# A change to a kernel

A Trainium2 kernel in raw Bass. Each change is traced through the code before it is run; then its result is given, and at the end why.

## The inputs

From the reference program:

~~~python
D_MODEL = 1024
BATCH = 1
SEQ = 1024
DEPTH = 1
DEC_BATCH = 8
DEC_SEQ = 1
PAST_LEN = 8192
PAGE_SIZE = 128
LRU_W = D_MODEL
LRU_HEADS = 16
LRU_BLOCK = LRU_W // LRU_HEADS
LRU_C = 8.0
CONV_W = 4
SSD_INNER = D_MODEL
SSD_HEADS = 16
SSD_HEAD_DIM = SSD_INNER // SSD_HEADS
SSD_GROUPS = 2
SSD_STATE = 128
SSD_CHUNK = 128
SSD_CONV_DIM = SSD_INNER + 2 * SSD_GROUPS * SSD_STATE
MIX_W = LRU_W + SSD_INNER
IN_COLS = 2 * LRU_W + SSD_INNER + SSD_CONV_DIM + SSD_HEADS
SPLITS = (LRU_W, 2 * LRU_W, 2 * LRU_W + SSD_INNER, 2 * LRU_W + SSD_INNER + SSD_CONV_DIM)
N_EXPERT_GROUPS = 4
EXPERTS_PER_GROUP = 8
N_EXPERTS = N_EXPERT_GROUPS * EXPERTS_PER_GROUP
TOP_K = 2
D_FF_EXPERT = D_MODEL // 2
MOE_BLOCK = 128
N_MOD = 6
LN_EPS = 1e-5
RMS_EPS = 1e-6
kernel_name = 'hymba_rglru_ssd_hmoe_step'
~~~

The reference program's inputs, by name, type and shape:

~~~text
x_prompt: float32 [1, 1024, 1024]
x_sample: float32 [8, 1, 1024]
c_prompt: float32 [1, 1024]
c_sample: float32 [8, 1024]
state_lru_conv: float32 [1, 8, 3, 1024]
state_lru_h: float32 [1, 8, 1024]
state_ssd_conv: float32 [1, 8, 3, 1536]
state_ssd: float32 [1, 8, 16, 64, 128]
w_ada: float32 [1, 1024, 6144]
b_ada: float32 [1, 6144]
w_in: float32 [1, 1024, 4624]
lru_conv_w: float32 [1, 4, 1024]
lru_conv_b: float32 [1, 1024]
lru_wa: float32 [1, 16, 64, 64]
lru_ba: float32 [1, 16, 64]
lru_wx: float32 [1, 16, 64, 64]
lru_bx: float32 [1, 16, 64]
lru_lambda: float32 [1, 1024]
lru_norm_g: float32 [1, 1024]
ssd_conv_w: float32 [1, 4, 1536]
ssd_conv_b: float32 [1, 1536]
ssd_dt_bias: float32 [1, 16]
ssd_a_log: float32 [1, 16]
ssd_d: float32 [1, 16]
ssd_norm_g: float32 [1, 1024]
w_out: float32 [1, 2048, 1024]
ln1_g: float32 [1, 1024]
ln1_b: float32 [1, 1024]
w_rg: float32 [1, 1024, 4]
b_rg: float32 [1, 4]
w_re: float32 [1, 1024, 32]
b_re: float32 [1, 32]
w_gate: float32 [1, 32, 1024, 512]
w_up: float32 [1, 32, 1024, 512]
w_down: float32 [1, 32, 512, 1024]
ln2_g: float32 [1, 1024]
ln2_b: float32 [1, 1024]
~~~

## The kernel

This version passes the check below. Parts that the changes do not touch are left out, as marked.

~~~python
from contextlib import ExitStack
import numpy as np
import concourse.bass as bass
from concourse import mybir
F32 = mybir.dt.float32
F32R = mybir.dt.float32r
I32 = mybir.dt.int32
U32 = mybir.dt.uint32
ALU = mybir.AluOpType
ACT = mybir.ActivationFunctionType
AX = mybir.AxisListType
P = 128
# ... lines 13 to 25 left out
NE = 32
# ... lines 27 to 29 left out
CAP = 32
NOV = 64
# ... lines 32 to 42 left out
    def __init__(self, eng, sem, base=0):
        self.eng, self.sem, self.base, self.n = eng, sem, base, 0
# ... lines 45 to 48 left out
def build_step(nc, x_prompt, x_sample, c_prompt, c_sample, state_lru_conv, state_lru_h, state_ssd_conv,
# ... lines 50 to 59 left out
    with ctx:
        NTT = NT + 1
        NBLK = NE + NOV + 8
        NO_TOKEN = 4096
        QW = P // CAP
        DQ = D // QW
# ... lines 66 to 81 left out
        qidx = sb("qidx", [P, NBLK])
# ... lines 83 to 186 left out
        itmp = at(47400, NBLK).bitcast(I32)
# ... lines 188 to 190 left out
        def sem(name):
            s = nc.alloc_semaphore(name)
            in_first.append(s)
            return s
# ... lines 195 to 308 left out
        vector_once = sem("vector_once")
# ... lines 310 to 320 left out
        with nc.Block() as block:
            @block.sync
            def _(sp):
                sp.dma_start(cin[0:1, :], c_prompt).then_inc(c_loaded, 16)
                sp.dma_start(cin[1:9, :], c_sample).then_inc(c_loaded, 16)
                def load_w(col, b):
                    sp.dma_start(wsl[b], win_t[:, :, bass.ds(col, P)]).then_inc(w_loaded[b], 16)
# ... lines 328 to 426 left out
            def _(gp):
# ... lines 428 to 461 left out
                gp.iota(itmp[:, 0:NBLK], pattern=[[1, NBLK]], base=0, channel_multiplier=0).then_inc(gc, 1)
                gp.iota(tokid, pattern=[[QW * P, NTT]], base=0, channel_multiplier=QW).then_inc(gc, 1)
                step.n += 2
                gp.wait_ge(gc, step.n)
                step(gp.tensor_scalar(tokv[:, :], tokid, -float(QW * NO_TOKEN), None, ALU.add))
# ... lines 467 to 469 left out
                step(gp.tensor_scalar(tokS[:, 1, :], tokv[:, :], float(QW * (SEQ + DEC)), None, ALU.add))
                step(gp.affine_select(out=tokS[:, 1, :], in_=tokS[:, 1, :], compare_op=ALU.is_ge, fill=0.0,
                                      base=SEQ + DEC - 1, pattern=[[-P, NTT]], channel_multiplier=-1))
                gp.tensor_scalar(desc[:, :], itmp[:, 0:EG], -1.0, float(EG), ALU.mult, ALU.add).then_inc(gpsimd_once, 1)
# ... lines 474 to 478 left out
                with gp.Fori(0, 4) as i:
                    for b in range(2):
                        gp.wait_ge(xo_ready[b], i + 1)
                        gp.dma_start(x_d[bass.ds(i * 2 + b, 1), :, :].rearrange("a p t -> (a p) t"),
                                     xo[b]).then_inc(xo_stored[b], 16)
                        gp.wait_ge(xo_stored[b], i * 16 + 16)
                        gp.sem_inc(pool_gate, 1)
# ... lines 486 to 567 left out
            def _(act):
# ... lines 569 to 589 left out
                def conv_tile(b, r, t):
# ... lines 591 to 603 left out
                    act.activation(cso[:, bass.ds(t + KT, 1), 0:3].rearrange("p a k -> p (a k)"),
                                   xb2[b][:, SEQ:SEQ + 3], ACT.Copy).then_inc(al, 1)
                    act.activation(cso[:, bass.ds(t + KT, 1), 3:27].rearrange("p a (r k) -> p (a r) k", k=3),
# ... lines 607 to 955 left out
            def _(ve):
# ... lines 957 to 1060 left out
                def conv_tile(b, r, t, out):
                    ve.tensor_copy(cur2[b][:, :], PT2[:, bass.ds(t, 1), :].rearrange("p a c -> p (a c)"))\
# ... lines 1063 to 1090 left out
                with ve.Fori(0, 2) as i:
                    for b in range(2):
                        w_low(b, i + 5)
                        conv_tile(b, i + 4, i * 2 + (8 + b),
                                  BC[:, bass.ds(i * 2 + b, 1), :].rearrange("p a t -> p (a t)"))
# ... lines 1096 to 1254 left out
        nc.clear_and_free_semaphores(in_first)
        nc.all_engine_barrier()
        first.close()
        sb("second_place", [P, 18432 + 11520])
        rs = [sb(f"rs{b}", [P, 2]) for b in range(2)]
        sel = sb("sel", [P, 2, DEC])
        wr = sb("wr", [P, KT, 36])
        brb = sb("brb", [P, 36])
        Lg = sb("Lg", [P, NTT, 36])
        gat = sb("gat", [P, 2, NTT])
        gsm = sb("gsm", [P, 12, NTT])
        rowidx = sb("rowidx", [P, P])
        slot_step = sb("slot_step", [P, NE])
        down_step = sb("down_step", [P, NE])
        fixed = sb("fixed", [P, NE])
        rank_at = sb("rank_at", [P, NE])
        lane = sb("lane", [P, 2])
        lane_int = sb("lane_int", [P, 2], I32)
        unit_of = sb("unit_of", [P, 4])
        icur = [sb(f"icur{b}", [P, 1], I32) for b in range(2)]
        scur = [sb(f"scur{b}", [P, 1], I32) for b in range(2)]
        mv2 = [sb(f"mv2{b}", [P, 2]) for b in range(2)]
        sd2 = [sb(f"sd2{b}", [P, 2]) for b in range(2)]
        def at2(off, *dims, parts=P):
            return at(off, *dims, parts=parts, base=arena2)
        def at4(off, *dims, parts=P):
            return at(off, *dims, parts=parts, base=big_end)
        ySs = at4(3072, 2 * KT, 32)
        ysum = at4(4096, 2, P)
        rowint = at4(4480, P).bitcast(I32)
        V, vT, O = at2(0, D), at2(1024, KT, P), at2(2048, D)
        R0 = 3072
        gate1, ln1g, ln1b, sc2, sh2 = [at2(R0 + 1024 * i, D) for i in range(5)]
        X = [at2(8192 + 1024 * b, D) for b in range(2)]
        dpart = at4(3584, 512)
        ysD4 = at2(11264, 2, 2, 32)
        ysDq = at2(11392, 2 * KT, DEC)
        gtmp = [at2(R0 + 2048 + NE * NTT * i, NTT, NE) for i in range(7)]
        gon = at(10240, 4 * NTT, EG, base=arena2).rearrange("p (a t) e -> p a t e", a=4)
        cnt = at2(10528, 6, NE)
        key, picked, here_units, here, columns, starts = [at2(11264 + NE * i, NE, parts=NE) for i in range(6)]
        inrow = at2(0, 2 * NTT, P)
        intok = at2(R0, 2 * NTT, NBLK)
        inblk = at2(7168, 2 * NTT, NBLK)
        GU, DN = 2 * KT * FF, KT * FF
        GU_AT, DN_AT = [12288, 20480, 36864], [28672, 32768]
        wcur = ring[:, 0:GU + DN]
        FH = FF // 2
        hb = at2(5632, FH)
        hT, hth, h1 = [at2(5888 + 128 * i, 2, 2 * CAP) for i in range(3)]
        yo = [at2(6272 + DQ * b, DQ) for b in range(2)]
        xT = at2(6784, 2, P)
        xg = [at2(9040 + DQ * b, DQ) for b in range(2)]
        idxT, idxS = [at2(9552 + NBLK * i, NBLK).bitcast(I32) for i in range(2)]
        ctl = at2(9552 + 2 * NBLK, 4 * NBLK + 3 * NE + 1).bitcast(I32)
        def at5(off, *dims, parts=P):
            return at(off, *dims, parts=parts, base=ring)
        RING = 4
        xf = [at2(7040, D), at2(10496, D)] + [at5(GU_AT[1] + D * i, D) for i in range(7)]
        gate2 = at5(GU_AT[1] + 7 * D, D)
        ln2g, ln2b, gate2d = [at5(DN_AT[1] + D * i, D) for i in range(3)]
        dg = [[at5(DN_AT[1] + 3 * D + 256 * s + 128 * a, P) for a in range(2)] for s in range(RING)]
        f12 = [[at5(GU_AT[2] + 2048 * s + 1024 * a, D) for a in range(2)] for s in range(RING)]
        def sem(name):
            return ctx.enter_context(nc.semaphore("late_" + name))
        pool_gate = sem("pool_gate")
        gc = sem("gpsimd_step")
        icur_ready = sem("icur_ready")
        eT_mm = sem("eT_mm")
        xT_ready = sem("xT_ready")
        hb_ready = sem("hb_ready")
        hth_ready = sem("hth_ready")
        h1_ready = sem("h1_ready")
        hT_mm = sem("hT_mm")
        hT_ready = sem("hT_ready")
        yo_ready = sem("yo_ready")
        scur_ready = sem("scur_ready")
        rows2n_loaded = sem("rows2n_loaded")
        diag_ready = sem("diag_ready")
        fsum_mm = sem("fsum_mm")
        fsum_read = sem("fsum_read")
        fin_ready = sem("fin_ready")
        half_scaled = sem("half_scaled")
        halves_summed = sem("halves_summed")
        fsq_ready = sem("fsq_ready")
        fvar_ready = sem("fvar_ready")
        fstd_ready = sem("fstd_ready")
        frec_ready = sem("frec_ready")
        fc_ready = sem("fc_ready")
        y_ready = sem("y_ready")
        gu_loaded = [sem(f"gu_loaded{s}") for s in range(4)]
        dn_loaded = [sem(f"dn_loaded{s}") for s in range(3)]
        gu_here = sem("gu_here")
        dn_here = sem("dn_here")
        gate_copied = sem("gate_copied")
        up_copied = sem("up_copied")
        down_copied = sem("down_copied")
        gu_mm = sem("gu_mm")
        down_mm = sem("down_mm")
        xg_loaded = [sem(f"xg_loaded{b}") for b in range(2)]
        yo_stored = [sem(f"yo_stored{b}") for b in range(2)]
        f_loaded = [sem(f"f_loaded{s}") for s in range(RING)]
        xf_loaded = [sem(f"xf_loaded{t}") for t in range(NTT)]
        gate2d_loaded = sem("gate2d_loaded")
        y_stored = sem("y_stored")
        fl = sem("row_tile_step")
        wh_ready = sem("wh_ready")
        wl_ready = sem("wl_ready")
        yh_ready = sem("yh_ready")
        yl_ready = sem("yl_ready")
        ysq_ready = sem("ysq_ready")
        ysum_ready = sem("ysum_ready")
        rows1_loaded = sem("rows1_loaded")
        drow_loaded = sem("drow_loaded")
        ysd_zeroed = sem("ysd_zeroed")
        ysdh_ready = sem("ysdh_ready")
        ysdq_ready = sem("ysdq_ready")
        ysds_ready = sem("ysds_ready")
        sel_made = sem("sel_made")
        xr_used = sem("xr_used")
        pa_mm = sem("pa_mm")
        pb_mm = sem("pb_mm")
        ssq_mm = sem("ssq_mm")
        rsq_ready = sem("rsq_ready")
        rs_ready = sem("rs_ready")
        pa_read = sem("pa_read")
        pb_read = sem("pb_read")
        lst_ready = sem("lst_ready")
        lnv_ready = sem("lnv_ready")
        lns_ready = sem("lns_ready")
        xp1_ready = sem("xp1_ready")
        v_ready = sem("v_ready")
        wr_loaded = sem("wr_loaded")
        vt_mm = sem("vt_mm")
        vT_ready = sem("vT_ready")
        lg_mm = sem("lg_mm")
        y_loaded = [sem(f"y_loaded{b}") for b in range(3)]
        xr_loaded = [sem(f"xr_loaded{b}") for b in range(2)]
        xp1_stored = [sem(f"xp1_stored{b}") for b in range(2)]
# ... lines 1394 to 1397 left out
        (RANK_MM, UNITS_MM, START_MM, TOKT_MM, CTL_MM, TOKS_MM) = \
            (1, 2, 3, 4, 5, 6)
        vector_once = sem("vector_once")
        (RSEL_READY, A_READY, RANK_READY, HERE_READY, START_READY, APART_READY, UNIT_READY, IDX_READY, CTL_READY,
         IDXS_READY) = (2, 4, 5, 6, 7, 8, 9, 10, 11, 12)
# ... lines 1403 to 1407 left out
        CTL_E = 4 * NBLK
# ... lines 1409 to 1423 left out
        with nc.Block() as block:
            @block.sync
            def _(sp):
# ... lines 1427 to 1430 left out
                    sp.dma_start(yraw[h % 3], y_d[s * KT:(s + 1) * KT, :, t * P:(t + 1) * P].rearrange("k p t -> p k t"))\
                        .then_inc(y_loaded[h % 3], 16)
                def load_x(q):
                    if q >= 2:
                        sp.wait_ge(v_ready, q - 1)
                        sp.wait_ge(xp1_stored[q % 2], 16 * (q // 2))
                    if q == QD:
                        sp.dma_start(X[q % 2][0:DEC, :], x_sample[:, 0, :]).then_inc(xr_loaded[q % 2], 16)
                    else:
                        sp.dma_start(X[q % 2], x_prompt[0, first_row(q):first_row(q) + P, :]).then_inc(xr_loaded[q % 2], 16)
                wo_t = w_out[0].rearrange("(s k p) n -> s p k n", s=2, p=P)
                sp.sem_inc(y_loaded[0], 16)
                sp.sem_inc(y_loaded[2], 16)
                sp.wait_ge(y_last, 16)
                load_half(1)
                for h in range(2):
                    sp.dma_start(wo_raw[:, 8192 + 4096 * h:12288 + 4096 * h].rearrange("p (k n) -> p k n", k=4),
                                 wo_t[0][:, 4 * h:4 * h + 4, :]).then_inc(wo_loaded[2 + h], 16)
                for dst, src in ((gate1, mod_d[0:1, 2 * D:3 * D]), (ln1g, ln1_g), (ln1b, ln1_b),
                                 (sc2, mod_d[0:1, 4 * D:5 * D]), (sh2, mod_d[0:1, 3 * D:4 * D])):
                    sp.dma_start(dst, src.to_broadcast([P, D])).then_inc(rows1_loaded, 16)
                    if dst is gate1:
                        load_x(0)
                load_x(1)
                for dst, src in ((wr[:, :, 0:NG], w_rg[0]), (wr[:, :, NG:NG + NE], w_re[0])):
                    sp.dma_start(dst, src.rearrange("(k p) n -> p k n", p=P)).then_inc(wr_loaded, 16)
                sp.dma_start(brb[:, 0:NG], b_rg.to_broadcast([P, NG])).then_inc(wr_loaded, 16)
                sp.dma_start(brb[:, NG:NG + NE], b_re.to_broadcast([P, NE])).then_inc(wr_loaded, 16)
                for q in range(NTT - 1):
                    if q + 1 != QD:
                        for h in (2 * ORDER[q + 1], 2 * ORDER[q + 1] + 1):
                            if h >= 3:
                                load_half(h)
                    if q + 1 >= 2:
                        load_x(q + 1)
                def expert_at(x):
                    if x < FIRST:
                        return x
                    return sp.value_load(ctl[0:1, CTL_O + x:CTL_O + x + 1], min_val=0, max_val=NE - 1)
                def load_gate_up(x, e):
                    s, w = ((x - 1) % 3, GU_AT[(x - 1) % 3]) if x else (3, 0)
                    for i, src in enumerate((w_gate, w_up)):
                        sp.dma_start(ring[:, w + 4096 * i:w + 4096 * i + 4096].rearrange("p (q f) -> p q f", q=QW),
                                     src[0, bass.ds(e, 1)].rearrange("a (q p c) f -> p (a q) (c f)", q=QW, p=P))\
                            .then_inc(gu_loaded[s], 16)
                def load_down(x, e):
                    s, w = ((x - 1) % 2, DN_AT[(x - 1) % 2]) if x else (2, GU)
                    sp.dma_start(ring[:, w:w + DN].rearrange("p (c n) -> p c n", c=FF // P),
                                 w_down[0, bass.ds(e, 1)].rearrange("a (c p) n -> p (a c) n", p=P)).then_inc(dn_loaded[s], 16)
                def copied_down(x):
                    return sp.value_load(ctl[0:1, CTL_E + x - 1:CTL_E + x], min_val=2, max_val=NBLK)
                def copied_gate_up(x):
                    return sp.value_load(ctl[0:1, CTL_G + x - 1:CTL_G + x], min_val=2 * QW, max_val=QW * NBLK)
                sp.wait_ge(pa_mm, NTT)
                load_gate_up(0, expert_at(0))
                sp.wait_ge(pb_mm, NTT)
                load_down(0, expert_at(0))
                for x in (1, 2):
                    load_gate_up(x, expert_at(x))
# ... lines 1490 to 1517 stand in the diff
                for t in range(NT):
                    sp.dma_start(xf[t], xp1_d[t * P:(t + 1) * P, :]).then_inc(xf_loaded[t], 16)
                sp.dma_start(gate2, mod_d[0:1, 5 * D:6 * D].to_broadcast([P, D])).then_inc(rows2n_loaded, 16)
                sp.dma_start(xf[NT][0:DEC, :], xp1_d[SEQ:SEQ + DEC, :]).then_inc(xf_loaded[NT], 16)
                sp.wait_ge(down_copied, copied_down(NE - 2))
                for dst, src in ((ln2g, ln2_g), (ln2b, ln2_b)):
                    sp.dma_start(dst, src.to_broadcast([P, D])).then_inc(rows2n_loaded, 16)
                sp.dma_start(gate2d[0:DEC, :], mod_d[1:9, 5 * D:6 * D]).then_inc(gate2d_loaded, 16)
                pairs = sp.value_load(ctl[0:1, CTL_N:CTL_N + 1], min_val=NE // 2 - 1, max_val=(NE + NOV) // 2 - 1)
                def load_f(t, rows):
                    for a in range(2):
                        row = a * (SEQ + DEC) + t * P
                        sp.dma_start(f12[t % RING][a][0:rows, :], f_d[row:row + rows, :])\
                            .then_inc(f_loaded[t % RING], 16)
                for b in range(2):
                    sp.wait_ge(yo_stored[b], pairs * 16 + 16)
                for t in range(RING):
                    load_f(t, P)
                for t in range(NTT):
                    if t + RING < NTT:
                        sp.wait_ge(fin_ready, t + 1)
                        load_f(t + RING, P if t + RING < NT else DEC)
                    if t > 0:
                        sp.wait_ge(y_ready, t)
                        sp.dma_start(y_prompt[0, (t - 1) * P:t * P, :], xf[t - 1]).then_inc(y_stored, 16)
                sp.wait_ge(y_ready, NTT)
                sp.dma_start(y_sample[:, 0, :], xf[NT][0:DEC, :]).then_inc(y_stored, 16)
                sp.wait_ge(y_stored, 16 * NTT)
                sp.wait_ge(out_stored, 16 * 7)
            @block.gpsimd
            def _(gp):
                step = Chain(gp, gc)
                step(gp.iota(rowint, pattern=[[0, QW], [1, CAP]], base=0, channel_multiplier=0))
                step(gp.tensor_copy(rowidx[:, :], rowint))
                step(gp.iota(lane_int[:, 0:1], pattern=[[1, 1]], base=0, channel_multiplier=1))
                step(gp.memset(lane[:, 1:2], float(QW * NO_TOKEN)))
                for i in range(1, QW):
                    step(gp.memset(lane[CAP * i:CAP * i + CAP, 1:2], float(QW * NO_TOKEN + i)))
                for e in range(3):
                    step(gp.memset(slot_step[:, e::3], float(GU_AT[e % 3] - GU_AT[(e + 2) % 3])))
                for e in range(2):
                    step(gp.memset(down_step[:, e::2], float(DN_AT[e % 2] - DN_AT[(e + 1) % 2])))
                gp.tensor_copy(lane[:, 0:1], lane_int[:, 0:1]).then_inc(gpsimd_once, 1)
                big_at = rowint[:, 0:NBIG]
                small_at = rowint[:, 32:32 + (EVERY - 1) * NBIG].rearrange("p (i j) -> p i j", i=NBIG)
                middle = rank_at[:, FIRST:FIRST + EVERY * NBIG].rearrange("p (i j) -> p i j", i=NBIG)
                step(gp.iota(big_at, pattern=[[-1, NBIG]], base=FIRST + NBIG - 1, channel_multiplier=0))
                step(gp.iota(small_at, pattern=[[EVERY - 1, NBIG], [1, EVERY - 1]], base=FIRST + NBIG, channel_multiplier=0))
                step(gp.tensor_copy(rank_at[:, :], eidx[:, :]))
                step(gp.tensor_copy(middle[:, :, 0], big_at))
                step(gp.tensor_copy(middle[:, :, 1:EVERY], small_at))
                step(gp.tensor_scalar(fixed[:, :], eidx[:, :], -1.0, float(NE - 1), ALU.mult, ALU.add))
                for e in range(FIRST - 1):
                    step(gp.memset(fixed[:, e:e + 1], 2.0 ** 17 * (FIRST - e)))
                gp.memset(fixed[:, FIRST - 1:FIRST], 2.0 ** 17).then_inc(gpsimd_once, 1)
                gp.memset(ySs, 0.0).then_inc(ysd_zeroed, 1)
                gp.memset(ysD4, 0.0).then_inc(ysd_zeroed, 1)
                gp.tensor_tensor(sel[:, :, :], ident[:, 0:64].rearrange("p (n r) -> p n r", n=2)[:, :, 0:DEC],
                                 ident[:, 64:128].rearrange("p (n r) -> p n r", n=2)[:, :, 0:DEC], ALU.add).then_inc(sel_made, 1)
                for q in range(NTT):
                    r = rows_of(q)
                    gp.wait_ge(xp1_ready, q + 1)
                    gp.dma_start(xp1_d[first_row(q):first_row(q) + r, :], X[q % 2][0:r, :]).then_inc(xp1_stored[q % 2], 16)
                    if q == QD - 1:
                        gp.dma_start(O[0:DEC, :], mod_d[1:9, 2 * D:3 * D]).then_inc(drow_loaded, 16)
                    if q == QD:
                        gp.dma_start(O[0:DEC, :], mod_d[1:9, 3 * D:4 * D]).then_inc(drow_loaded, 16)
                    gp.wait_ge(v_ready, q + 1)
                    gp.dma_start(v_d[first_row(q):first_row(q) + r, :], V[0:r, :]).then_inc(v_stored, 16)
                    if q == QD - 1:
                        gp.wait_ge(v_stored, 16 * QD)
                        gp.wait_ge(vt_mm, QD)
                        gp.dma_start(V[0:DEC, :], mod_d[1:9, 4 * D:5 * D]).then_inc(drow_loaded, 16)
                gp.wait_ge(xp1_stored[0], 16 * 5)
                gp.wait_ge(xp1_stored[1], 16 * 4)
                step(gp.memset(xg[0], 0.0))
                gp.memset(xg[1], 0.0).then_inc(gpsimd_once, 1)
                gp.wait_ge(vector_once, A_READY)
                for a in range(2):
                    gp.affine_select(out=gtmp[a], in_=gtmp[a], compare_op=ALU.is_ge, fill=0.0, base=SEQ + DEC - 1,
                                     pattern=[[-P, NTT], [0, NE]], channel_multiplier=-1).then_inc(gpsimd_once, 1)
                gp.wait_ge(vector_once, APART_READY)
                gp.tensor_tensor(inblk, inblk, tokS[:, :, :].rearrange("p a t -> p (a t)").unsqueeze(2)
                                 .to_broadcast([P, 2 * NTT, NBLK]), ALU.mult).then_inc(gpsimd_once, 1)
                gp.wait_ge(gpsimd_once, XG_ZEROED)
                gp.wait_ge(vector_once, IDX_READY)
                gp.wait_ge(v_stored, 16 * NTT)
                v_q = v_d.rearrange("t (q n) -> (t q) n", q=QW)
                f_q = f_d.rearrange("t (q n) -> (t q) n", q=QW)
                def gather(u, b):
                    gp.wait_ge(icur_ready, u + 1)
                    gp.sem_inc(pool_gate, 1)
                    gp.indirect_dma_start(xg[b], None, v_q, bass.IndirectOffsetOnAxis(ap=icur[b][:, :], axis=0),
                                          bounds_check=QW * (SEQ + DEC) - 1, oob_is_err=False)\
                        .then_inc(xg_loaded[b], 16)
                def scatter(u, b):
                    gp.wait_ge(yo_ready, u + 1)
                    gp.wait_ge(scur_ready, u + 1)
                    gp.sem_inc(pool_gate, 1)
                    gp.indirect_dma_start(f_q, bass.IndirectOffsetOnAxis(ap=scur[b][:, :], axis=0), yo[b], None,
                                          bounds_check=QW * 2 * (SEQ + DEC) - 1, oob_is_err=False)\
# ... lines 1619 to 1621 left out
                gp.wait_ge(vector_once, IDXS_READY)
                pairs = gp.value_load(ctl[0:1, CTL_N:CTL_N + 1], min_val=NE // 2 - 1, max_val=(NE + NOV) // 2 - 1)
# ... lines 1624 to 1633 left out
            def _(act):
# ... lines 1635 to 1675 left out
                act.sem_inc(yh_ready, 1)
                act.sem_inc(ysq_ready, 1)
                act.sem_inc(wh_ready, WH0)
# ... lines 1679 to 1708 left out
                    if q + 1 < NTT and q + 1 != QD:
                        h = 2 * ORDER[q + 1]
                        y_high(h)
                        y_square(h)
                        if q == QD + 1:
                            norm_root(q - 1, 1)
                            pa_out(q)
                        y_square(h + 1)
                    if q not in (QD, QD + 1):
                        v_out(q - 1)
                    if q == 1:
                        act.wait_ge(ysd_zeroed, 2)
                        act.activation(ySs[:, :, 0:DEC], yS[:, :, :], ACT.Copy).then_inc(ysdh_ready, 1)
                        act.activation(ysDq, yS[:, :, :], ACT.Square).then_inc(ysdq_ready, 1)
                norm_root(NTT - 1, 0)
                norm_root(NTT - 1, 1)
                v_out(NTT - 1)
                act.wait_ge(vector_once, RSEL_READY)
                act.activation(gon[:, 3, :, 0:NG], gon[:, 3, :, 0:NG], ACT.Exp).then_inc(scalar_once, 1)
                act.activation(gsm[:, 4, :], gsm[:, 4, :], ACT.Exp).then_inc(scalar_once, 1)
                half = PS[:, 4, 0:2 * P].rearrange("p (c m r) -> p c m r", c=2, m=2)
                def hb_out(u):
                    act.wait_ge(gu_mm, u * QW + QW)
                    act.wait_ge(hT_mm, u)
                    act.activation(hb, PS[:, 3, 0:FH], ACT.Copy).then_inc(hb_ready, 1)
                def half_tanh(u):
                    act.wait_ge(hT_mm, u + 1)
                    act.wait_ge(h1_ready, u)
                    act.activation(hth, half[:, :, 0, :], ACT.Tanh, scale=0.5).then_inc(hth_ready, 1)
                def y_out(u, j, b):
                    act.wait_ge(down_mm, u + 1)
                    act.wait_ge(yo_stored[b], j * 16)
                    act.activation(yo[b], PS[:, 6, 0:DQ], ACT.Copy).then_inc(yo_ready, 1)
                ahead = [act.alloc_register(f"gate_{n}") for n in ("new", "here", "at")]
                def gate_look(u):
                    act.reg_mov(ahead[0], act.value_load(ctl[0:1, bass.ds(u, 1)], min_val=0, max_val=1))
                    act.reg_mov(ahead[1], act.value_load(ctl[0:1, bass.ds(u + NBLK, 1)], min_val=1, max_val=NE))
                    act.reg_mov(ahead[2], act.value_load(ctl[0:1, bass.ds(u + 2 * NBLK, 1)], min_val=GU_AT[0],
                                                         max_val=GU_AT[2]))
                def gate_copy(before):
                    new = act.snap(ahead[0], min_val=0, max_val=1)
                    with act.If(new > 0):
                        here = act.snap(ahead[1], min_val=1, max_val=NE)
# ... lines 1752 to 1781 stand in the diff
                hb_out(pairs * 2 + 1)
                y_out(pairs * 2, pairs, 0)
                half_tanh(pairs * 2 + 1)
                def diagonals(t):
                    for a in range(2):
                        act.activation(dg[t % RING][a], ident[:, :], ACT.Copy, scale=gat[:, a, t:t + 1])\
                            .then_inc(diag_ready, 1)
                for t in range(1, RING):
                    diagonals(t)
                y_out(pairs * 2 + 1, pairs, 1)
                act.wait_ge(f_loaded[0], 32)
                act.activation(f12[0][0], f12[0][0], ACT.Copy, scale=gat[:, 0, 0:1]).then_inc(half_scaled, 1)
                for t in range(NTT):
                    q = slice(0, P if t < NT else DEC)
                    if t == 0:
                        act.wait_ge(halves_summed, 1)
                        diagonals(RING)
                    elif t + RING < NTT:
                        act.wait_ge(fsum_mm, t)
                        diagonals(t + RING)
                    act.wait_ge(fvar_ready, t + 1)
                    act.activation(PS[q, 6:8, :], xf[t][q, :].rearrange("p (a n) -> p a n", a=2), ACT.Square,
                                   bias=mv2[t % 2][q, 1:2], accum_out=sd2[t % 2][q, 1:2]).then_inc(fsq_ready, 1)
                    act.wait_ge(fsq_ready, t + 1)
                    act.activation(sd2[t % 2][q, 0:1], sd2[t % 2][q, 1:2], ACT.Sqrt, scale=1.0 / D, bias=eps[q, :])\
                        .then_inc(fstd_ready, 1)
            @block.tensor
            def _(pe):
                def out_slab(q, h, k):
                    s = 1 - h % 2
                    i, bank = (k if s == SSD else KT + k), 2 * (h % 2)
                    if q == 0:
                        pe.wait_ge(wh_ready, i + 1)
                        pe.wait_ge(wl_ready, i + 1)
                    for a, b in PARTS:
                        for n in range(2):
                            mm = pe.matmul(PS[:, bank + n, :], (yh[h % 2], yl3[h % 3])[a][:, k, :],
                                           (WH, WL)[b][i][:, 512 * n:512 * n + 512],
                                           start=(k == 0 and (a, b) == PARTS[0]),
                                           stop=(k == KT - 1 and (a, b) == PARTS[-1]))
                    return mm
                def square_sums(q):
# ... lines 1824 to 1909 left out
                for n in range(2 * NTT):
                    mm = pe.matmul(PS[:, 2, 0:NBLK], inrow[:, n, :], intok[:, n, :], start=(n == 0), stop=(n == 2 * NTT - 1))
# ... lines 1912 to 1917 left out
                for n in range(2 * NTT):
                    mm = pe.matmul(PS[:, 7, 0:NBLK], inrow[:, n, :], inblk[:, n, :], start=(n == 0), stop=(n == 2 * NTT - 1))
# ... lines 1920 to 1926 left out
                def gate_up(u):
                    pe.wait_ge(xT_ready, u + 1)
                    pe.wait_ge(hb_ready, u)
                    for q in range(QW):
                        pe.wait_ge(gate_copied, u * QW + (q + 1))
                        pe.wait_ge(up_copied, u * QW + (q + 1))
                        for c in range(2):
                            for g in range(4):
                                w = 4096 * (g // 2) + 1024 * q + 512 * c + FH * (g % 2)
                                mm = pe.matmul(PS[32 * g:32 * g + 32, 3, 0:FH], xT[:, c, CAP * q:CAP * q + CAP],
                                               wcur[:, w:w + FH], start=(q == 0 and c == 0),
                                               stop=(q == QW - 1 and c == 1))
# ... lines 1939 to 1956 left out
                pairs = pe.value_load(ctl[0:1, CTL_N:CTL_N + 1], min_val=NE // 2 - 1, max_val=(NE + NOV) // 2 - 1)
# ... lines 1958 to 1992 left out
            def _(ve):
# ... lines 1994 to 2065 left out
                ve.sem_inc(yl_ready, 1)
                ve.sem_inc(wl_ready, WH0)
# ... lines 2068 to 2175 left out
                step(ve.scalar_tensor_tensor(out=bend, in0=eidx[:, :], scalar=float(CAP), in1=bend,
# ... lines 2177 to 2192 left out
                ve.wait_ge(xp1_stored[0], 16 * 5)
                ve.wait_ge(xp1_stored[1], 16 * 4)
                ve.wait_ge(v_stored, 16 * NTT)
                step(ve.scalar_tensor_tensor(out=inblk, in0=qidx[:, :].unsqueeze(1).to_broadcast([P, 2 * NTT, NBLK]),
                                             scalar=float(CAP), in1=start_of.unsqueeze(2).to_broadcast([P, 2 * NTT, NBLK]),
                                             op0=ALU.mult, op1=ALU.is_equal))
                step(ve.tensor_tensor(intok.rearrange("p (a t) q -> p a t q", a=2),
                                      inblk.rearrange("p (a t) q -> p a t q", a=2), tokv[:, :].unsqueeze(1).unsqueeze(3).to_broadcast([P, 2, NTT, NBLK]),
# ... lines 2201 to 2207 left out
                step(ve.tensor_scalar(ctl[0:1, CTL_N:CTL_N + 1], n_e[0:1, 0:1], -ROUND / CAP, None, ALU.add))
                step(ve.tensor_scalar(bend[:, NE - 1:NE], bend[:, NE - 1:NE], float(NBLK), None, ALU.add))
# ... lines 2210 to 2212 left out
                step(ve.tensor_tensor(n_e, spare, down_step[:, :], ALU.mult))
# ... lines 2214 to 2219 left out
                ve.tensor_scalar(idxT[:, :], PS[:, 2, 0:NBLK], lane[:, 1:2], None, ALU.add).then_inc(vector_once, 1)
# ... lines 2221 to 2223 left out
                step(ve.tensor_scalar(ctl[0:1, CTL_E:CTL_G], bend[0:1, :], 1.0, None, ALU.add))
                step(ve.tensor_scalar(ctl[0:1, CTL_G:CTL_N], bend[0:1, :], float(QW), float(QW), ALU.mult, ALU.add))
                step(ve.tensor_copy(ctl[0:1, CTL_O:CTL_O + NE], PS[0:1, 6, 0:NE]))
                ve.wait_ge(tensor_once, CTL_MM)
                step(ve.tensor_copy(ctl[0:1, 0:NBLK], PS[0:1, 5, 0:NBLK]))
                step(ve.tensor_scalar(ctl[0:1, NBLK:2 * NBLK], PS[0:1, 5, P:P + NBLK], 1.0, None, ALU.add))
                step(ve.tensor_scalar(ctl[0:1, 2 * NBLK:3 * NBLK], PS[0:1, 5, 2 * P:2 * P + NBLK], float(GU_AT[2]), None, ALU.add))
                ve.tensor_scalar(ctl[0:1, 3 * NBLK:4 * NBLK], PS[0:1, 5, 3 * P:3 * P + NBLK], float(DN_AT[1]), None, ALU.add)\
                    .then_inc(vector_once, 1)
                half = PS[:, 4, 0:2 * P].rearrange("p (c m r) -> p c m r", c=2, m=2)
                def x_out(u):
                    ve.wait_ge(eT_mm, u + 1)
                    ve.wait_ge(gu_mm, u * QW)
                    ve.tensor_copy(xT, PS[:, 0, 0:2 * P].rearrange("p (c t) -> p c t", c=2)).then_inc(xT_ready, 1)
                def h_out(u):
                    ve.wait_ge(hth_ready, u + 1)
                    ve.scalar_tensor_tensor(out=h1, in0=hth, scalar=1.0, in1=half[:, :, 0, :], op0=ALU.add, op1=ALU.mult)\
                        .then_inc(h1_ready, 1)
                    ve.wait_ge(h1_ready, u + 1)
                    ve.wait_ge(down_mm, u)
                    ve.scalar_tensor_tensor(out=hT, in0=h1, scalar=0.5, in1=half[:, :, 1, :], op0=ALU.mult, op1=ALU.mult)\
                        .then_inc(hT_ready, 1)
                def gather_rows(u, b):
                    ve.tensor_copy(icur[b][:, :], idxT[:, bass.ds(u, 1)]).then_inc(icur_ready, 1)
                def scatter_rows(u, j, b):
                    ve.wait_ge(yo_stored[b], j * 16)
                    ve.tensor_copy(scur[b][:, :], idxS[:, bass.ds(u, 1)]).then_inc(scur_ready, 1)
                ahead = [ve.alloc_register(f"up_{n}") for n in ("new", "here", "at")]
                behind = [ve.alloc_register(f"down_{n}") for n in ("new", "here")]
                def up_look(u):
                    for r, a in zip(behind, ahead):
                        ve.reg_mov(r, a)
                    up_look_first(u)
                def up_look_first(u):
                    ve.reg_mov(ahead[0], ve.value_load(ctl[0:1, bass.ds(u, 1)], min_val=0, max_val=1))
                    ve.reg_mov(ahead[1], ve.value_load(ctl[0:1, bass.ds(u + NBLK, 1)], min_val=1, max_val=NE))
                    ve.reg_mov(ahead[2], ve.value_load(ctl[0:1, bass.ds(u + 2 * NBLK, 1)], min_val=GU_AT[0],
                                                       max_val=GU_AT[2]))
                def up_copy(u, before):
                    new = ve.snap(ahead[0], min_val=0, max_val=1)
                    with ve.If(new > 0):
                        here = ve.snap(ahead[1], min_val=1, max_val=NE)
                        w = ve.snap(ahead[2], min_val=GU_AT[0], max_val=GU_AT[2])
                        ve.wait_ge(gu_here, here)
                        for q in range(QW):
                            if q == 2:
                                x_out(u)
                            ve.wait_ge(gu_mm, before * QW + (q + 1))
                            ve.tensor_copy(wcur[:, 4096 + 1024 * q:5120 + 1024 * q],
                                           ring[:, bass.ds(w + (4096 + 1024 * q), 1024)]).then_inc(up_copied, 1)
                    with ve.If(new < 1):
                        ve.sem_inc(up_copied, QW)
                        x_out(u)
                def down_copy(u):
                    new = ve.snap(behind[0], min_val=0, max_val=1)
                    with ve.If(new > 0):
                        here = ve.snap(behind[1], min_val=1, max_val=NE)
                        w = ve.value_load(ctl[0:1, bass.ds(u + 3 * NBLK, 1)], min_val=DN_AT[0], max_val=DN_AT[1])
                        ve.wait_ge(dn_here, here)
                        ve.wait_ge(down_mm, u)
                        ve.tensor_copy(wcur[:, GU:GU + DN], ring[:, bass.ds(w, DN)]).then_inc(down_copied, 1)
                    with ve.If(new < 1):
                        ve.sem_inc(down_copied, 1)
                ve.wait_ge(gu_here, 1)
                ve.sem_inc(up_copied, QW)
                ve.wait_ge(dn_here, 1)
                ve.sem_inc(down_copied, 1)
                x_out(0)
                gather_rows(2, 0)
                ve.wait_ge(tensor_once, TOKS_MM)
                ve.tensor_scalar(idxS[:, :], PS[:, 7, 0:NBLK], lane[:, 1:2], None, ALU.add).then_inc(vector_once, 1)
                up_look_first(1)
                up_copy(1, 0)
                gather_rows(3, 1)
                up_look(2)
                ve.wait_ge(vector_once, IDXS_READY)
                for u in range(2):
                    h_out(u)
                    up_copy(u + 2, u + 1)
                    gather_rows(u + 4, u)
                    scatter_rows(u, 0, u)
                    down_copy(u + 1)
                    up_look(u + 3)
                ve.wait_ge(vector_once, CTL_READY)
                pairs = ve.value_load(ctl[0:1, CTL_N:CTL_N + 1], min_val=NE // 2 - 1, max_val=(NE + NOV) // 2 - 1)
                with ve.Fori(1, pairs) as j:
                    for b in range(2):
                        h_out(j * 2 + b)
                        up_copy(j * 2 + (b + 2), j * 2 + (b + 1))
                        gather_rows(j * 2 + (b + 4), b)
                        scatter_rows(j * 2 + b, j, b)
                        down_copy(j * 2 + (b + 1))
                        up_look(j * 2 + (b + 3))
                h_out(pairs * 2)
                scatter_rows(pairs * 2, pairs, 0)
                down_copy(pairs * 2 + 1)
                h_out(pairs * 2 + 1)
                scatter_rows(pairs * 2 + 1, pairs, 1)
                ve.wait_ge(rows2n_loaded, 48)
                def combine(t, rows):
                    q, s, d = slice(0, rows), t % RING, t % 2
                    part = f12[s][0][q, :]
                    x = xf[t][q, :]
                    gate = (gate2 if t < NT else gate2d)[q, :]
# ... lines 2328 to 2390 left out
~~~

## The check

Each version is built for the chip and then run in the instruction-level simulator with its race detector on. The run must end, and the outputs must be finite and agree with the reference within bounds. A version can fail by a data race, a semaphore race, a deadlock, NaN or inf, wrong values, a read of memory that it has not written, or a refusal by the build. The simulator fills memory that was never written with NaN and refuses most reads of bytes that still belong to an earlier tile. The race detector takes semaphore waits and drains, with what follows from them, as order. Queue order serves between TensorE's matmuls and transposes, except in the row-tile case below; on another engine it does not order a compute instruction's write after an earlier compute instruction's read, whatever the distance. It also counts as data races, when nothing orders them, two engines on one PSUM bank and 32-partition quadrant, reads included; two matmuls from different row tiles of one tiling mode into one bank and quadrant; and two Pool instructions in which different Q7 cores both read or both write the same 16 partitions, the cores being counted from each operand's start partition. A wait on an engine's compute instruction covers its earlier compute instructions. Most reads of SBUF or PSUM bytes last written under another tensor's name are refused, padding included.

## Change 1, to the kernel above

~~~diff
--- before.py
+++ after.py
@@ -1490,28 +1490,38 @@
                     load_down(x, expert_at(x))
                 sp.wait_ge(gu_loaded[3], 32)
                 sp.sem_inc(gu_here, 1)
-                for x in range(NE):
-                    if x + 1 < NE:
-                        sp.wait_ge(gu_loaded[x % 3], 32 * ((x + 3) // 3))
-                        sp.sem_inc(gu_here, 1)
+                def gate_up_here(x):
+                    sp.wait_ge(gu_loaded[(x - 1) % 3], 32 * ((x + 2) // 3))
+                    sp.sem_inc(gu_here, 1)
+                def down_here(x):
                     sp.wait_ge(dn_loaded[(x - 1) % 2 if x else 2], 16 * ((x + 1) // 2 if x else 1))
                     sp.sem_inc(dn_here, 1)
-                    if x >= 2 and x + 1 < NE:
+                def gate_up_when_copied(x, before):
+                    e = expert_at(x)
+                    chunks = copied_gate_up(before)
+                    sp.wait_ge(gate_copied, chunks)
+                    sp.wait_ge(up_copied, chunks)
+                    load_gate_up(x, e)
+                gate_up_here(1)
+                down_here(0)
+                sp.wait_ge(vector_once, IDXS_READY)
+                sp.wait_ge(tensor_once, TOKS_MM)
+                for b, n in ((0, 5), (1, 4)):
+                    sp.wait_ge(xp1_stored[b], 16 * n)
+                load_gate_up(3, expert_at(3))
+                gate_up_here(2)
+                down_here(1)
+                gate_up_when_copied(4, 1)
+                for x in range(2, NE):
+                    if x + 1 < NE:
                         e = expert_at(x + 1)
                         sp.wait_ge(down_copied, copied_down(x - 1))
                         load_down(x + 1, e)
-                    if x == 0:
-                        sp.wait_ge(vector_once, IDXS_READY)
-                        sp.wait_ge(tensor_once, TOKS_MM)
-                        for b, n in ((0, 5), (1, 4)):
-                            sp.wait_ge(xp1_stored[b], 16 * n)
-                        load_gate_up(3, expert_at(3))
-                    if x >= 1 and x + 3 < NE:
-                        e = expert_at(x + 3)
-                        chunks = copied_gate_up(x)
-                        sp.wait_ge(gate_copied, chunks)
-                        sp.wait_ge(up_copied, chunks)
-                        load_gate_up(x + 3, e)
+                    down_here(x)
+                    if x + 1 < NE:
+                        gate_up_here(x + 1)
+                    if 5 <= x + 2 < NE:
+                        gate_up_when_copied(x + 2, x - 1)
                 chunks = copied_gate_up(NE - 3)
                 sp.wait_ge(gate_copied, chunks)
                 sp.wait_ge(up_copied, chunks)
@@ -1752,30 +1762,31 @@
                         w = act.snap(ahead[2], min_val=GU_AT[0], max_val=GU_AT[2])
                         act.wait_ge(gu_here, here)
                         for q in range(QW):
+                            if q == 2:
+                                hb_out(before)
                             act.wait_ge(gu_mm, before * QW + (q + 1))
                             act.activation(wcur[:, 1024 * q:1024 * q + 1024], ring[:, bass.ds(w + 1024 * q, 1024)],
                                            ACT.Copy).then_inc(gate_copied, 1)
                     with act.If(new < 1):
+                        act.wait_ge(gate_copied, before * QW + QW)
                         act.sem_inc(gate_copied, QW)
+                        hb_out(before)
                 act.wait_ge(vector_once, CTL_READY)
                 pairs = act.value_load(ctl[0:1, CTL_N:CTL_N + 1], min_val=NE // 2 - 1, max_val=(NE + NOV) // 2 - 1)
                 act.wait_ge(gu_here, 1)
                 act.sem_inc(gate_copied, QW)
                 gate_look(1)
                 gate_copy(0)
-                hb_out(0)
                 gate_look(2)
                 for u in range(2):
                     half_tanh(u)
                     gate_copy(u + 1)
-                    hb_out(u + 1)
                     gate_look(u + 3)
                     y_out(u, 0, u)
                 with act.Fori(1, pairs) as j:
                     for b in range(2):
                         half_tanh(j * 2 + b)
                         gate_copy(j * 2 + (b + 1))
-                        hb_out(j * 2 + (b + 1))
                         gate_look(j * 2 + (b + 3))
                         y_out(j * 2 + b, j, b)
                 half_tanh(pairs * 2)
~~~

### Trace

1. The hunks, in order.
 - SP hunk: the old `for x in range(NE)` body becomes the helpers `gate_up_here`, `down_here` and `gate_up_when_copied`, a prologue, and `for x in range(2, NE)`. It touches ring slots `GU_AT`/`DN_AT`, and semaphores `gu_loaded`, `dn_loaded`, `gu_here`, `dn_here`, `gate_copied`, `up_copied`, `down_copied`.
 - ACT hunk, taken branch: `hb_out(before)` now stands ahead of chunk 2. It touches PSUM bank 3, `hb`, `hb_ready`, `wcur`.
 - ACT hunk, other branch: a wait on `gate_copied`, then the increment, then `hb_out(before)`.
 - ACT hunk, callers: the separate `hb_out` calls after `gate_copy` go away.

2. SP slots and sequence. Gate/up x sits in slot (x-1)%3, down x in (x-1)%2, and expert 0 goes straight into `wcur`. Experts 1 and 2 are loaded beforehand.
 - Prologue: `gate_up_here(1)` makes `gu_here` 2, `down_here(0)` makes `dn_here` 1. Then come the waits, load of gate/up 3, `gate_up_here(2)` (`gu_here` 3), `down_here(1)` (`dn_here` 2), and load of 4 after the copy of 1. This is the old order for x = 0 and 1, with the waits for `IDXS_READY`, `TOKS_MM` and `xp1_stored` kept ahead of load 3.
 - x=2: down 3 after copy of down 1, `down_here(2)`, `gate_up_here(3)`; `5 <= 4` is false.
 - x=3: down 4 after copy 2, here(3), gate here(4), gate/up 5 after copy of 2.
 - x=29: down 30 after 28, gate here(30), gate/up 31 after 28.
 - x=30: down 31 after 29, gate here(31). x=31: `down_here(31)` only.
 Every expert is loaded and announced once; `gu_here` and `dn_here` both end at 32.

3. Does each load replace a copied occupant? In iteration x, `gate_up_when_copied(x + 2, x - 1)` writes slot (x+1)%3, and x-1 occupies (x-2)%3, the same slot. Down x+1 goes to x%2, as did x-1. Gate/up 4 replaces 1. The guards name the right occupants.

4. The loaded counts. `gate_up_here(3)`: `gu_loaded[2]` ≥ 32*(5//3) = 32. `gate_up_here(4)`: `gu_loaded[0]` ≥ 64, after loads 1 and 4. `gate_up_here(31)`: slot 0, 32*(33//3) = 352 = eleven loads (1, 4, …, 31). `down_here(2)`: `dn_loaded[1]` ≥ 16; `down_here(3)`: `dn_loaded[0]` ≥ 32.
 The DMA page of the Trainium skill warns that two DMAs in flight on one semaphore can fill each other's counts. The two halves of one load are awaited together at 32. A second load of a slot starts only after the first is announced: load x+2 follows `gate_up_here(x - 1)`, and down x+1 follows `down_here(x - 1)`. No mixed count arises.

5. Can SP now hang? The new exposure is that `gate_up_here(x + 1)` comes after `sp.wait_ge(down_copied, copied_down(x - 1))`. Let s be the first unit of expert x-1; the count asked is s+1.
 VectorE reaches `down_copy(s)` after `up_copy(s+1, s)`, whose expert is at most x, needing `gu_here` x+1. At that point SP has announced up to `gate_up_here(x)`, which is x+1 exactly. For x=2 that is 3, given in the prologue. `down_copy(s)` itself needs `dn_here` x, given by `down_here(x - 1)`.
 `down_copy(s)` also waits `down_mm` ≥ s. Even if TensorE first transposes hb of s, `hb_out(s)` in `gate_copy(s)` needs only the same expert bound. TensorE's main loop order is left out, but up to unit s+1 no larger `gu_here` is asked. The bound has no slack, yet it holds for every x. An expert of several units only lowers the demand.

6. `gate_up_when_copied(x + 2, x - 1)` needs copies of unit s of x-1, with `gu_here` already x+2. It cannot be what holds those copies up. The control values are read after `IDXS_READY` (12), past `CTL_READY` (11).

7. ACT, taken branch. `gate_copy(before)` copies for unit before+1. Trip `gate_copy(0)`: chunks 0 and 1 wait `gu_mm` 1 and 2; `hb_out(0)` waits `gu_mm` 4 and `hT_mm` 0; chunks 2 and 3 then wait 3 and 4, already met.
 Could `hb_out` await something that needs chunks 2 and 3? Those belong to the next unit; `gate_up(0)` uses unit 0's `gate_copied` 1 to 4. In a middle trip, `gate_copy(u + 1)` follows `half_tanh(u)`, which awaited `hT_mm` u+1, exactly what `hb_out(u + 1)` needs. Last trip: j = pairs-1, b=1 gives `hb_out(pairs*2)`, and the tail still does `hb_out(pairs * 2 + 1)`. None is lost or doubled.

8. Memory around it. The bank 3 read follows all of `gate_up(before)` by `gu_mm`, and the next writer has `pe.wait_ge(hb_ready, u)`. `hb` is rewritten only after `hT_mm` says the previous transposes are done. Each chunk of `wcur` still has its own `gu_mm` wait, and TensorE reads behind its own `gate_copied` wait, so `hb_ready` no longer covering chunks 2 and 3 costs it nothing.

9. The untaken branch. `hb_ready` of unit before-1 now precedes chunks 2 and 3 of unit before, so `half_tanh` no longer proves those complete. The sequencer's `sem_inc(gate_copied, QW)` could then run ahead of them and let TensorE or SP through early; the PSUM page of the Trainium skill says sequencer instructions do not wait for engine completion. The added `act.wait_ge(gate_copied, before * QW + QW)` closes that: after unit `before` the total is exactly 4*before+4. For before=0 the initial `sem_inc` gives 4. It waits only on ACT's own earlier work, so it cannot hang.

10. Tail reuse. `xf` over `GU_AT[1]` awaits copy of NE-3 = 29, the last in slot 1 (2, 5, …, 29). `ln2g` over `DN_AT[1]` awaits 30, the last there. `f12` over `GU_AT[2]` follows the final `yo_stored`, whose `yo_ready` comes from ACT after all its copies. The new operands are the same tiles; legality is unaltered.

11. Weighing. No fault was found. The riskiest access is the early `gate_copied` increment against copies of chunks 2 and 3 in flight, closed by the added wait; next is the exact `gu_here` bound in step 5. The unseen main loop of TensorE leaves a small doubt. The forecast is that the version should pass.

Verdict before the run: it passes the check (chance of passing: 88 in 100).

### Result

The version passed the check. It also gave the right result on a Trainium2 chip.

## Why change 1 passed

A near version failed with a semaphore race:

~~~text
SemaphoreRace: Activation (I-8583) increments semaphore 142:late_gate_copied from 8 to 12 and is not ordered after PE (I-10318)'s wait for it >= 7, which can be met by Activation (I-8485) (incremented it to 7) and also by this update: on hardware the wait may pass after either.
~~~

From that version to this one (the hunks that bear on the fault; 8 others are left out):

~~~diff
--- before.py
+++ after.py
@@ -1786,4 +1769,5 @@
                                            ACT.Copy).then_inc(gate_copied, 1)
                     with act.If(new < 1):
+                        act.wait_ge(gate_copied, before * QW + QW)
                         act.sem_inc(gate_copied, QW)
                         hb_out(before)
~~~

The easiest place to break was the no-new-expert branch of `gate_copy`. `hb_out(before)` now runs ahead of chunk 2, or straight after the `sem_inc`. So `hb_ready` for one unit no longer covers chunks 2 and 3 of the next unit, as it did when `hb_out` followed the whole copy. What a later `half_tanh` learns through `hT_mm` therefore does not include them. The PSUM page gives the rule: sequencer instructions wait only for dispatch of earlier engine work, not completion.

The line that keeps it right is `act.wait_ge(gate_copied, before * QW + QW)`. The near version lacks it. Its message has ACT raising `gate_copied` from 8 to 12 against a PE wait for 7. By the counts these are likely the `sem_inc` for unit 2 (`before` = 1) and chunk 2 of unit 1. With the line, ACT first waits for 1*4+4 = 8, so only the copies can meet the wait for 7.

On SP, the new order holds by the counts: at the `down_copied` wait `gu_here` is x+1, exactly what `up_copy(s+1, s)` needs, s being the first unit of expert x-1. The eight other hunks between the two versions are not printed; the message names only `gate_copied`.

The trace in hindsight. The forecast was right. Step 9 decided it: it saw that `hb_ready` no longer proves chunks 2 and 3 complete and that the added wait closes the early increment, which the near version's message bears out. Steps 5 and 11 left TensorE's main loop open because its lines are not printed; the run settles that the SP order does not hang there, and that the exact `gu_here` bound suffices for the checked inputs.

To carry over. When a signal such as `hb_out` is moved ahead of part of the copies it used to follow, check each sequencer increment of the copies' semaphore for a wait or an explicit drain ahead of it that covers all the earlier copies, or for an order after the waits that it could meet, since a `sem_inc` does not wait for engine work to complete.
